# A change to a kernel

A Trainium2 kernel in raw Bass for eight cores. Each change is traced through the code before it is run; then its result is given, and at the end why.

## The inputs

From the reference program:

~~~python
D_MODEL = 1024
BATCH = 1
SEQ = 512
DEPTH = 1
CHUNK = 64
EPS = 1e-6
NEG_INF = -1e30
SSD_EXPAND = 2
D_SSD = SSD_EXPAND * D_MODEL
SSD_HEAD_DIM = 64
SSD_HEADS = D_SSD // SSD_HEAD_DIM
SSD_GROUPS = 4
SSD_STATE = 128
CONV_K = 4
CONV_DIM = D_SSD + 2 * SSD_GROUPS * SSD_STATE
ATTN_HEAD_DIM = 64
ATTN_HEADS = D_MODEL // ATTN_HEAD_DIM
ATTN_KV_HEADS = 4
ROPE_DIM = ATTN_HEAD_DIM // 4
ROPE_THETA = 500000.0
IDX_HEADS = 8
IDX_DIM = 64
DSA_MAX_TOPK = 256
QBLOCK = 128
IN_SIZES = (D_SSD, CONV_DIM, SSD_HEADS,
            ATTN_HEADS * ATTN_HEAD_DIM, ATTN_KV_HEADS * ATTN_HEAD_DIM, ATTN_KV_HEADS * ATTN_HEAD_DIM,
            IDX_HEADS * IDX_DIM, IDX_DIM, IDX_HEADS,
            D_MODEL, D_MODEL)
IN_DIM = sum(IN_SIZES)
PEER_HEADS = 8
PEER_TOPK = 16
N_KEYS = 128
N_EXPERTS = N_KEYS * N_KEYS
PEER_DKEY = 128
PEER_BLOCK = 128
kernel_name = "hybrid_ssd_dsa_peer_adaln_block"
~~~

The reference program's inputs, by name, type and shape, before any split over the cores:

~~~text
x: float32 [1, 512, 1024]
c: float32 [1, 1024]
positions: int32 [1, 512]
w_ada: float32 [1, 1024, 6144]
b_ada: float32 [1, 6144]
g_norm1: float32 [1, 1024]
g_norm2: float32 [1, 1024]
w_in: float32 [1, 1024, 9320]
conv_w: float32 [1, 4, 3072]
conv_b: float32 [1, 3072]
dt_bias: float32 [1, 32]
a_log: float32 [1, 32]
d_skip: float32 [1, 32]
g_ssd: float32 [1, 2048]
q_norm_g: float32 [1, 64]
k_norm_g: float32 [1, 64]
w_ssd_br: float32 [1, 2048, 1024]
w_attn_br: float32 [1, 1024, 1024]
w_out: float32 [1, 1024, 1024]
w_peer_q: float32 [1, 1024, 1024]
peer_subkeys: float32 [1, 8, 2, 128, 64]
peer_u: float32 [1, 16384, 1024]
peer_v: float32 [1, 16384, 1024]
~~~

## The kernel

This version passes the check below. Parts that the changes do not touch are left out, as marked.

~~~python
from contextlib import ExitStack
from itertools import islice
import numpy as np
import concourse.bass as bass
from concourse import mybir
P = 128
CORES = 8
T, D = 512, 1024
OWN = T // CORES
OWN0 = T - OWN
NT, NK = T // P, D // P
EPS = 1e-6
BIG = 1e30
SSD_H, SSD_P, SSD_G, SSD_N = 32, 64, 4, 128
D_SSD = SSD_H * SSD_P
NY = D_SSD // P
GH = SSD_H // SSD_G
NX = (D_SSD + 2 * SSD_G * SSD_N) // P
CONV_K = 4
AH, KVH, DH = 16, 4, 64
HH = AH // 2
IH = 8
TOPK = 128
ROT = 8
ROPE_THETA = 500000.0
PH, PK, NKEYS = 8, 16, 128
QH = PH // 2
C_Z, C_XS, C_B, C_C, C_DT = 0, 2048, 4096, 4608, 5120
C_Q, C_K, C_QI, C_KI, C_WI, C_G = 5152, 6176, 6688, 7200, 7264, 7272
NSMALL = SSD_H + DH + IH
CW = 512
UW = 1024
RING = 8
AC = 512
THIRD = 2 * D
SLOTS = QH * PK
TWO_PI = 2 * np.pi
# ... lines 38 to 40 left out
MAGIC = 12582912.0
PI_F = 3.1415925
OWN_PRODUCTS = ("z0", "z1", "gs", "ga")
ROW_TILES = (3, 8, 12)
FIRST_ROUNDS = 5
ATTN0 = 6
TP_BANK = (2, 3, 4, 5, 6, 4, 5, 6, 7)
OUT_UNITS = [(n, j) for n in range(2) for j in (0, 2, 1, 3)]
# ... lines 49 to 56 left out
    tiles = iter([("b", j) for j in range(4)] + [(f"xs{b}", j) for b in range(SSD_G) for j in range(4)])
# ... lines 58 to 65 left out
SIDE = [("br_a", 7), ("out", OUT_UNITS[0][1]), ("out", OUT_UNITS[1][1])]
ALL_UNITS = unit_names()
UNITS = [u for u in ALL_UNITS if u not in SIDE]
UNIT_AT = {n: i for i, n in enumerate(UNITS)}
VEC_ORDER = {u: i for i, u in enumerate(u for u in UNITS if u[0] == "ada0")}
ROW_ORDER = {u: i for i, u in enumerate(u for u in UNITS if u[0] == "row")}
SPLIT = {u: i for i, u in enumerate(u for u in UNITS if u[0] == "b" or u[0].startswith("xs"))}
PE_UNITS = [u for u in ALL_UNITS if u not in SPLIT and u not in VEC_ORDER and u not in ROW_ORDER]
LAST = {u[0]: u for u in PE_UNITS}
PE_ORDER = {u: i for i, u in enumerate(u for u in PE_UNITS if LAST[u[0]] != u)}
class Steps:
    def __init__(self, eng, sem):
        self.eng, self.sem, self.n = eng, sem, 0
    def __call__(self, ins):
        ins.then_inc(self.sem, 1)
        self.n += 1
        return ins
    def wait(self, behind=0):
        if self.n > behind:
            self.eng.wait_ge(self.sem, self.n - behind)
def build(nc, A):
    F, R, U32, I32 = mybir.dt.float32, mybir.dt.float32r, mybir.dt.uint32, mybir.dt.int32
    ALU, ACT, AX = mybir.AluOpType, mybir.ActivationFunctionType, mybir.AxisListType
    BASE = 16512
    KB = 1024
    def at(name, shape, kb, dt=F):
        return nc.alloc_sbuf_tensor_at(name, shape, dt, offset=BASE + int(kb * KB))
    cpos = [64 * KB]
    def const(name, shape, dt=F):
        n = 4 * int(np.prod(shape[1:]))
        t = nc.alloc_sbuf_tensor_at(name, shape, dt, offset=BASE + cpos[0])
        cpos[0] += (n + 31) // 32 * 32
        assert cpos[0] <= 85 * KB, name
        return t
    hTh, hTl = at("hTh", [P, NK, T], 0, R), at("hTl", [P, NK, T], 16, R)
    ring = at("ring", [P, RING, UW], 32)
    ident, ones, tri, after = const("ident", [P, P]), const("ones", [P, P]), const("tri", [P, P]), const("after", [P, P])
# ... lines 103 to 114 left out
    wS, eacs = const("wS", [P, NT, SSD_H]), const("eacs", [P, SSD_H // 2])
    wi = const("wi", [P, IH // 2])
    side0 = nc.alloc_sbuf_tensor_at("side0", [P, UW], F, offset=BASE + cpos[0])
    dt, ad, w_small = const("dt", [P, NT, SSD_H]), const("ad", [P, NT, SSD_H]), const("w_small", [P, NK, NSMALL])
    sm = const("sm", [P, 96])
    xT = at("xT", [P, NK, T], 85)
# ... lines 121 to 139 left out
    kiT = at("kiT", [P, T], 175)
    qT = at("qT", [P, HH // 2, P], 173)
    qiT = at("qiT", [P, 2, P], 177)
    mb = at("mb", [P, T], 180)
    y = at("y", [P, D_SSD // 2], 182)
    z = at("z", [P, D_SSD // 2], 186)
    rr = at("rr", [P, SSD_H, OWN], 182)
    gs, ga = at("gs", [P, CW], 190), at("ga", [P, CW], 192)
    attn = at("attn", [P, HH * DH], 194)
    cacC = at("cacC", [P, SSD_G, OWN], 190)
    cC = at("cC", [P, SSD_G, OWN], 206)
    cbm = at("cbm", [P, SSD_G, OWN], 192)
    hsq = at("hsq", [P, NT * KVH + HH, DH], 196)
    rot = at("rot", [P, 4, 32, ROT], 202)
    spl = at("spl", [P, 4, P], 141)
    rl = at("rl", [P, 4, T], 149)
    sco, work = at("sco", [P, T], 196), at("work", [P, T], 198)
    selm, eqm, cum = at("selm", [P, T], 200), at("eqm", [P, T], 202), at("cum", [P, T], 204)
    pm, pexp, pts = at("pm", [P, 2, T], 196), at("pexp", [P, 2, T], 200), at("pts", [P, 2, NT, P], 109)
    ytmp, ysq = at("ytmp", [P, CW], 204), at("ysq", [P, CW], 204)
# ... lines 160 to 182 left out
    NB, OVER_RING = len(row_kb), len(row_kb) - RING
    ctx = ExitStack()
    with ctx:
        bank = [ctx.enter_context(nc.psum_tensor(f"bank{i}", [P, 512], F)) for i in range(8)]
        def sem(name):
            return ctx.enter_context(nc.semaphore(name))
# ... lines 189 to 194 left out
        late_in, row_mm, row_out, row_added = sem("late_in"), sem("row_mm"), sem("row_out"), sem("row_added")
        row_scaled, msh_done, h_scaled, h_hi = sem("row_scaled"), sem("msh_done"), sem("h_scaled"), sem("h_hi")
        h_lo, w_hi, w_lo = sem("h_lo"), sem("w_hi"), sem("w_lo")
        sq_done, sq_pair, ssq_done, mean_done = sem("sq_done"), sem("sq_pair"), sem("ssq_done"), sem("mean_done")
        root_done, h_ready = sem("root_done"), sem("h_ready")
        kv_done, kv_out, small_done, small_out = sem("kv_done"), sem("kv_out"), sem("small_done"), sem("small_out")
        qi_done, qi_out, q_done, q_out = sem("qi_done"), sem("qi_out"), sem("q_done"), sem("q_out")
        rope_arg, rope_done, k_ready, q_ready = sem("rope_arg"), sem("rope_done"), sem("k_ready"), sem("q_ready")
        dt_in, sp_act, sp_ln, ad_done = sem("dt_in"), sem("sp_act"), sem("sp_ln"), sem("ad_done")
        c_done, c_first, c_conv, c_ready = sem("c_done"), sem("c_first"), sem("c_conv"), sem("c_ready")
        tile_done, tile_first, conv_done, silu_done = sem("tile_done"), sem("tile_first"), sem("conv_done"), sem("silu_done")
        rr_done, suf_done, suf_exp, seg_done, seg_exp = sem("rr_done"), sem("suf_done"), sem("suf_exp"), sem("seg_done"), sem("seg_exp")
        cb_done, m_done, w_done = sem("cb_done"), sem("m_done"), sem("w_done")
        tp_done, tp_out = sem("tp_done"), sem("tp_out")
        ix_done, rl_done, ixs_done, fold_done, ixm_done = sem("ix_done"), sem("rl_done"), sem("ixs_done"), sem("fold_done"), sem("ixm_done")
        xt_done, xt_out, st_done, st_out, yo_done, y_out = sem("xt_done"), sem("xt_out"), sem("st_done"), sem("st_out"), sem("yo_done"), sem("y_out")
        own_done, own_out = sem("own_done"), sem("own_out")
        s_done, negmax, exp_done, pt_done = sem("s_done"), sem("negmax"), sem("exp_done"), sem("pt_done")
        pt_out, pv_done, attn_done = sem("pt_out"), sem("pv_done"), sem("attn_done")
# ... lines 214 to 224 left out
        block = ctx.enter_context(nc.Block())
        N_FIRST, N_CONSTS, N_LATE = 3, 16, 7
        product_done = {"kv": (kv_done, NT), "qi": (qi_done, 1), "q": (q_done, 1), "c": (c_done, 1),
                        "br_s": (brs_done, 1), "br_a": (bra_done, 1), "out": (o_done, 1)}
        for b, name in enumerate(OWN_PRODUCTS):
            product_done[name] = (own_done, b + 1)
        def unit(u):
            return side[SIDE.index(u)][:] if u in SIDE else ring[:, UNIT_AT[u] % RING]
        def wait_unit(eng, u):
            if u in SIDE:
                eng.wait_ge(side_in, 16 * len(SIDE))
                return
            i = UNIT_AT[u]
            eng.wait_ge(unit_in[i % RING], 16 * (i // RING + 1))
        def lo_hi(t, h):
            return t[64 * h:64 * h + 64]
        @block.sync
        def _(sp):
# ... lines 243 to 258 left out
            for k in range(0, NK, 4):
                sp.dma_start(xT[:, k:k + 4], x3[:, k:k + 4]).then_inc(x_in[k // 4], 16)
            for i in range(4):
                load(i)
# ... lines 263 to 274 left out
            def half_rows(t, n, r, done):
                for h in range(2):
                    sp.dma_start(lo_hi(t, h), A[n][2 * r + h:2 * r + h + 1, :].partition_broadcast(64)).then_inc(done, 16)
            half_rows(gssd, "g_ssd", 0, consts_in)
            half_rows(gt1, "b_rows", 0, consts_in)
# ... lines 280 to 302 left out
        def _(pool):
# ... lines 304 to 323 left out
            def low_part(u):
                m = SPLIT[u]
                pool.wait_ge(w_hi, m + 1)
                pool.tensor_tensor(wlo[m % 2][:], unit(u), whi[:, m % 2].bitcast(F), ALU.subtract).then_inc(w_lo, 1)
            for k in range(NK):
                pool.wait_ge(h_scaled, k + 1)
                pool.wait_ge(msh_done, k + 1)
                pool.tensor_tensor(xT[:, k], xT[:, k], msh[:, k % 2], ALU.add).then_inc(h_ready, 1)
            for k in range(NK):
                pool.wait_ge(h_hi, k + 1)
                pool.tensor_tensor(hTl[:, k], xT[:, k], hTh[:, k].bitcast(F), ALU.subtract).then_inc(h_lo, 1)
            for u in UNITS:
                if u in SPLIT:
                    low_part(u)
                elif u in ROW_ORDER:
                    row, k = u[1] // NK, u[1] % NK
                    if k == 0:
# ... lines 341 to 343 left out
                        else:
                            pool.wait_ge(mod_mm, NK // 2)
                        pool.tensor_scalar(ada[:], unit(u), cT[:, 0:1], 0.0, ALU.mult, ALU.add).then_inc(row_added, 1)
                    else:
                        pool.wait_ge(row_scaled, ROW_ORDER[u] - row)
                        pool.wait_ge(row_added, ROW_ORDER[u])
                        pool.tensor_tensor(ada[:], ada[:], unit(u), ALU.add).then_inc(row_added, 1)
            for n in range(2 * SLOTS):
                s = n % SLOTS
# ... lines 353 to 366 left out
        def _(act):
# ... lines 368 to 370 left out
            for k in range(NK):
                if k % 4 == 0:
                    act.wait_ge(x_in[k // 4], 16)
                act.activation(xsq[:, k], xT[:, k], ACT.Square).then_inc(sq_done, 1)
            act.wait_ge(consts_made, 1)
            act.wait_ge(ssq_done, 1)
            act.activation(rms[:, 0], bank[7][:], ACT.Sqrt, scale=1.0 / D, bias=eps[:]).then_inc(root_done, 1)
            def high_part(u):
                m = SPLIT[u]
                wait_unit(act, u)
                if m >= 2:
                    act.wait_ge(tile_done, m - 1)
                act.activation(whi[:, m % 2], unit(u), ACT.Copy).then_inc(w_hi, 1)
            tile_unit = list(SPLIT)
            for k in range(NK):
                act.wait_ge(mod_out, k // 2 + 1)
                if k >= 2:
                    act.wait_ge(h_ready, k - 1)
                act.activation(msh[:, k % 2], mask[:], ACT.Copy, scale=mod[:, k, 0:1]).then_inc(msh_done, 1)
            for k in range(NK):
                act.wait_ge(h_ready, k + 1)
                act.activation(hTh[:, k], xT[:, k], ACT.Copy).then_inc(h_hi, 1)
            act.activation(own_h[:], xT[:, :, OWN0:], ACT.Copy).then_inc(h_hi, 1)
            act.wait_ge(rope_arg, 2)
            act.activation(cosT[:], cosT[:], ACT.Sin).then_inc(rope_done, 1)
            act.activation(sinT[:], sinT[:], ACT.Sin).then_inc(rope_done, 1)
            for t in range(NT):
                act.wait_ge(kv_done, t + 1)
                act.activation(kk[:, t, 0:KVH].rearrange("p h d -> p (h d)"), bank[t][:, 0:256], ACT.Copy).then_inc(kv_out, 1)
                act.activation(vt[:, t], bank[t][:, 256:512], ACT.Copy).then_inc(kv_out, 1)
            sm4 = bank[4][:, 0:NT * 96].rearrange("p (t c) -> p t c", t=NT)
            act.wait_ge(small_done, 1)
            act.activation(dt[:], sm4[:, :, 0:SSD_H], ACT.Copy).then_inc(small_out, 1)
            act.activation(kk[:, :, KVH], sm4[:, :, SSD_H:96], ACT.Copy).then_inc(small_out, 1)
            act.wait_ge(mean_done, 1)
            act.activation(sm[:, 32:48], sm[:, 0:16], ACT.Sqrt).then_inc(root_done, 1)
            act.wait_ge(qi_done, 1)
            act.activation(qq[:, HH:].rearrange("p h d -> p (h d)"), bank[5][:, 0:256], ACT.Copy).then_inc(qi_out, 1)
            act.activation(wi[:], bank[5][:, 256:260], ACT.Copy, scale=float(IH ** -0.5)).then_inc(qi_out, 1)
            act.wait_ge(dt_in, 1)
            act.activation(spl[:, 0], spl[:, 1], ACT.Exp, scale=-1.0).then_inc(sp_act, 1)
            act.activation(alog[:], alog[:], ACT.Exp).then_inc(sp_act, 1)
            act.wait_ge(sp_ln, 1)
            act.activation(spl[:, 2], spl[:, 2], ACT.Ln).then_inc(sp_act, 1)
            act.wait_ge(q_done, 1)
            act.activation(qq[:, 0:HH].rearrange("p h d -> p (h d)"), bank[6][:], ACT.Copy).then_inc(q_out, 1)
            act.wait_ge(mean_done, 2)
            act.activation(sm[:, 48:56], sm[:, 16:24], ACT.Sqrt).then_inc(root_done, 1)
            high_part(tile_unit[0])
            high_part(tile_unit[1])
            act.wait_ge(c_done, 1)
            for f in range(SSD_G):
                m = NX - SSD_G + f
                act.activation(cacC[:, f], bank[7][:, f * P + 64:f * P + P], ACT.Identity, scale=convw[:, m, 3:4],
                               bias=convb[:, m:m + 1]).then_inc(c_first, 1)
            def first_tap(n):
                m = NY + n if n < 4 else n - 4
                act.wait_ge(tile_done, n + 1)
                if n >= 2:
                    act.wait_ge(silu_done, n - 1)
                act.activation(cacc[:, n % 2], bank[n % 2][:], ACT.Identity, scale=convw[:, m, 3:4],
                               bias=convb[:, m:m + 1]).then_inc(tile_first, 1)
                if 0 < n < len(tile_unit) - 2:
                    high_part(tile_unit[n + 2])
            def silu(n):
                act.wait_ge(conv_done, n + 1)
                if n >= 6:
                    act.wait_ge(xt_done, n - 5)
                act.activation(bT[:, n] if n < 4 else xsl[:, n % 2], cacc[:, n % 2], ACT.Silu).then_inc(silu_done, 1)
            tp_dst = [kT[:, 0], kT[:, 1], kiT[:], qT[:].rearrange("p j c -> p (j c)"), qiT[:].rearrange("p j c -> p (j c)")]
            tp_dst += [btok[:, k].rearrange("p g n -> p (g n)") for k in range(NT)]
            def tp_evac(n):
                act.wait_ge(tp_done, n + 1)
                w = 256 if n == 4 else 512
                act.activation(tp_dst[n], bank[TP_BANK[n]][:, 0:w], ACT.Copy).then_inc(tp_out, 1)
            for n in range(3):
                tp_evac(n)
            act.wait_ge(c_conv, SSD_G)
            act.activation(cC[:], cacC[:], ACT.Silu).then_inc(c_ready, 1)
            first_tap(0)
# ... lines 451 to 459 left out
                silu(n)
            def scaled_row(j):
                if j % NK:
                    wait_unit(act, ("row", j))
                    act.activation(unit(("row", j)), unit(("row", j)), ACT.Copy, scale=cT[:, j % NK:j % NK + 1]).then_inc(row_scaled, 1)
            scaled_row(1)
            act.wait_ge(suf_done, 1)
            act.activation(wS[:, 0:3].rearrange("p t h -> p (t h)"), bank[2][:, 0:96], ACT.Exp).then_inc(suf_exp, 1)
            act.activation(wS[0:64, 3], bank[2][0:64, 96:128], ACT.Exp).then_inc(suf_exp, 1)
            act.activation(eacs[:], bank[3][:, 0:16], ACT.Exp).then_inc(suf_exp, 1)
            act.wait_ge(ixs_done, 1)
            for g in range(SSD_G):
                act.wait_ge(seg_done, g + 1)
                act.activation(mT[64:128, GH * g:GH * g + GH].rearrange("p h l -> p (h l)"), bank[4 + g][64:128, :],
                               ACT.Exp).then_inc(seg_exp, 1)
            def state_copy(g):
                act.wait_ge(st_done, g + 1)
                if g:
                    act.wait_ge(yo_done, g)
                act.activation(st[:], bank[5][:], ACT.Copy).then_inc(st_out, 1)
            def y_square(g):
                p0 = slice(64 * (g // 2), 64 * (g // 2) + 64)
                act.wait_ge(yz_done, g + 1)
                if g:
                    act.wait_ge(ysq_done, g)
                act.activation(ysq[p0], y[p0, CW * (g % 2):CW * (g % 2) + CW], ACT.Square,
                               accum_out=sm[p0, 64 + g:65 + g]).then_inc(ysq_done, 1)
            def y_sqrt(g):
                p0 = slice(64 * (g // 2), 64 * (g // 2) + 64)
                act.wait_ge(ysq_done, g + 1)
                act.activation(sm[p0, 72 + g:73 + g], sm[p0, 64 + g:65 + g], ACT.Sqrt, scale=1.0 / CW, bias=eps[p0]).then_inc(root_done, 1)
            def y_transposed(g):
                act.wait_ge(yt_done, g + 1)
                act.activation(yT[:, 4 * g:4 * g + 4].rearrange("p j t -> p (j t)"), bank[6][:, 0:256], ACT.Copy).then_inc(yt_out, 1)
            def own_product(i):
                dst = (z[:, 0:CW], z[:, CW:], gs[:], ga[:])[i]
                act.wait_ge(own_done, i + 1)
                act.activation(dst, bank[3][:], ACT.Silu if i < 2 else ACT.Sigmoid).then_inc(own_out, 1)
            for t in range(NY):
# ... lines 499 to 505 left out
                if a == HH + 1:
                    act.wait_ge(quarters_done, 1)
                    act.activation(attnT[:].rearrange("p j c -> p (j c)"), bank[4][:], ACT.Copy).then_inc(quarters_out, 1)
                if t and t % 4 == 0:
                    own_product(t // 4 - 1)
# ... lines 511 to 516 left out
                if 0 <= a < HH:
                    act.wait_ge(pt_done, a + 1)
                    if a >= 2:
                        act.wait_ge(pv_done, a - 1)
                    act.activation(pts[:, a % 2].rearrange("p t c -> p (t c)"), bank[4][:], ACT.Copy).then_inc(pt_out, 1)
                if t >= 5 and t % 4 == 1:
                    state_copy((t - 5) // 4)
# ... lines 524 to 535 left out
            for i in range(2):
                act.wait_ge(quarters_done, 2 + i)
                act.activation(mgT[:, 2 * i:2 * i + 2].rearrange("p j c -> p (j c)"), bank[(5, 3)[i]][:, 256 * i:256 * i + 256],
                               ACT.Copy).then_inc(quarters_out, 1)
            for i in range(2):
                act.wait_ge(x1_done, i + 1)
# ... lines 542 to 545 left out
            for i in range(2):
                act.wait_ge(quarters_done, 4 + i)
                act.activation(h2T[:, 2 * i:2 * i + 2].rearrange("p j c -> p (j c)"), bank[(5, 7)[i]][:, 256 * i:256 * i + 256],
                               ACT.Copy).then_inc(quarters_out, 1)
            for j in range(QH):
                act.wait_ge(pq_done, j + 1)
                act.activation(pq[:, j * P:(j + 1) * P], bank[j][:, 0:P], ACT.Copy).then_inc(pq_out, 1)
                act.wait_ge(pqt_done, j + 1)
                act.activation(pqT[:, j], bank[4 + j % 2][:, 0:P], ACT.Copy).then_inc(pqt_out, 1)
                act.wait_ge(sc_done, j + 1)
                act.activation(sc[:, j, 0], bank[6][:, 0:NKEYS], ACT.Copy).then_inc(sc_out, 1)
                act.activation(sc[:, j, 1], bank[7][:, 0:NKEYS], ACT.Copy).then_inc(sc_out, 1)
            act.wait_ge(h2f_done, 1)
            for h in range(2):
                act.activation(h2[:, CW * h:CW * h + CW], bank[h][:], ACT.Copy).then_inc(h2_out, 1)
            def best_exp(j):
                act.wait_ge(idx_ready, 2 * j + 2)
                act.activation(gex[:, PK * j:PK * j + PK], sv[:, j], ACT.Exp, bias=gsm[:, j, 0:1],
                               accum_out=gsm[:, j, 1:2]).then_inc(gexp_done, 1)
            def gelu(j):
                act.wait_ge(dot_done, PK * j + PK)
                act.activation(gel[:, PK * j:PK * j + PK], dots[:, PK * j:PK * j + PK], ACT.Gelu).then_inc(gelu_done, 1)
# ... lines 568 to 579 left out
        def _(dve):
            step = Steps(dve, dve_step)
            def do(ins):
                step(ins)
                step.wait()
# ... lines 585 to 603 left out
            def h_tiles(n):
                ks = slice(2 * n, 2 * n + 2)
                dve.wait_ge(mod_mm, n + 1)
                do(dve.tensor_tensor(mod[:, ks], bank[5 + n % 2][:, 0:4].rearrange("p (k i) -> p k i", i=2), bada[:, ks], ALU.add))
                dve.sem_inc(mod_out, 1)
                do(dve.scalar_tensor_tensor(a1[:, ks], mod[:, ks, 1], 1.0, g1[:, ks], ALU.add, ALU.mult))
                for k in (2 * n, 2 * n + 1):
                    dve.scalar_tensor_tensor(xT[:, k], xT[:, k], a1[:, k:k + 1], rms[:, 1], ALU.mult, ALU.mult).then_inc(h_scaled, 1)
            dve.wait_ge(cond_done, 1)
            ada_unit(0, 0)
# ... lines 614 to 643 left out
            NKH = NT * KVH
# ... lines 645 to 661 left out
            def rope(blocks):
# ... lines 663 to 673 left out
                step.wait()
            dve.wait_ge(kv_out, 2 * NT)
            head_norm([(kk[:, t, 0:KVH], KVH * t) for t in range(NT)], 0, NKH, kg)
            dve.wait_ge(rope_done, 2)
# ... lines 678 to 687 left out
            do(dve.scalar_tensor_tensor(r_, w_, -1.0, v_, ALU.add, ALU.add))
            dve.sem_inc(sp_ln, 1)
            dve.wait_ge(sp_act, 3)
            do(dve.tensor_tensor(w_, w_, v_, ALU.add))
            do(dve.tensor_tensor(w_, w_, u_, ALU.mult))
            do(dve.reciprocal(r_, r_))
            do(dve.tensor_tensor(w_, w_, r_, ALU.mult))
            do(dve.scalar_tensor_tensor(dt[:], dt[:], 0.0, w_, ALU.max, ALU.add))
            do(dve.tensor_tensor(dt[:], dt[:], maskt[:].unsqueeze(2).to_broadcast([P, NT, SSD_H]), ALU.mult))
            do(dve.scalar_tensor_tensor(ad[:], dt[:], -1.0, alog[:].unsqueeze(1).to_broadcast([P, NT, SSD_H]), ALU.mult, ALU.mult))
            dve.sem_inc(ad_done, 1)
            dve.tensor_tensor(rr[64:128], tri[64:128, 64:128].unsqueeze(1).to_broadcast([64, SSD_H, OWN]),
                              ad[64:128, 3].unsqueeze(2).to_broadcast([64, SSD_H, OWN]), ALU.mult).then_inc(rr_done, 1)
            dve.wait_ge(q_out, 1)
            head_norm([(qq[:, 0:HH], NKH)], NKH, HH, qg)
            dve.wait_ge(qi_out, 2)
            rope([(qq[:], NT, (KVH + 1) * NT)])
            dve.sem_inc(q_ready, 1)
            for f in range(SSD_G):
                m = NX - SSD_G + f
                dve.wait_ge(c_first, SSD_G)
                for k in range(1, CONV_K):
                    ins = dve.scalar_tensor_tensor(cacC[:, f], bank[7][:, f * P + 64 - k:f * P + P - k],
# ... lines 711 to 715 left out
            def conv(n):
                m = NY + n if n < 4 else n - 4
                dve.wait_ge(tile_first, n + 1)
                for k in range(1, CONV_K):
                    ins = dve.scalar_tensor_tensor(cacc[:, n % 2, k:], bank[n % 2][:, 0:T - k], convw[:, m, 3 - k:4 - k],
                                                   cacc[:, n % 2, k:], ALU.mult, ALU.add)
                    if k < CONV_K - 1:
                        do(ins)
                    else:
                        ins.then_inc(conv_done, 1)
            def index_scores():
                for n in range(4):
                    dve.wait_ge(rl_done, n + 1)
                    if n == 0:
                        ins = dve.tensor_scalar(sco[:], rl[:, 0], wi[:, 0:1], None, ALU.mult)
                    else:
                        ins = dve.scalar_tensor_tensor(sco[:], rl[:, n], wi[:, n:n + 1], sco[:], ALU.mult, ALU.add)
                    do(ins)
                dve.sem_inc(ixs_done, 1)
            def index_mask():
                dve.wait_ge(fold_done, 1)
                do(dve.tensor_tensor(sco[:], bank[6][:], mask[:], ALU.mult))
                dve.sem_inc(ixm_done, 1)
                do(dve.tensor_scalar(work[:], mask[:], -1.0, BIG, ALU.add, ALU.mult))
                do(dve.tensor_tensor(sco[:], sco[:], work[:], ALU.add))
            def top_rounds(a, b):
                for r in range(a, b):
                    src = sco if r == 0 else work
                    do(dve.max(sm[:, 0:8], src[:]))
                    if r < TOPK // 8 - 1:
                        do(dve.match_replace(work[:], sm[:, 0:8], src[:], -3e38))
            def select():
                do(dve.tensor_scalar(selm[:], sco[:], sm[:, 7:8], 0.0, ALU.is_gt, ALU.add, accum_out=sm[:, 8:9]))
                do(dve.tensor_scalar(eqm[:], sco[:], sm[:, 7:8], None, ALU.is_equal))
                do(dve.tensor_tensor_scan(cum[:], eqm[:], eqm[:], 0.0, ALU.add, ALU.max))
                do(dve.tensor_scalar(sm[:, 9:10], sm[:, 8:9], -1.0, float(TOPK), ALU.mult, ALU.add))
                do(dve.scalar_tensor_tensor(cum[:], cum[:], sm[:, 9:10], eqm[:], ALU.is_le, ALU.mult))
                do(dve.tensor_tensor(selm[:], selm[:], cum[:], ALU.add))
                do(dve.tensor_scalar(mb[:], selm[:], -1.0, BIG, ALU.add, ALU.mult))
                do(dve.tensor_scalar(eqm[:], mask[:], -1.0, BIG, ALU.add, ALU.mult))
                do(dve.tensor_tensor(mb[:], mb[:], eqm[:], ALU.min))
            def mod_row(row, b, n):
                dve.wait_ge(row_mm, n)
                dve.tensor_tensor(row[:], bank[b][:], row[:], ALU.add).then_inc(row_out, 1)
            conv(0)
            index_scores()
            conv(1)
            conv(2)
            index_mask()
            top_rounds(0, 2)
            conv(3)
            top_rounds(2, FIRST_ROUNDS)
            dve.wait_ge(suf_exp, 3)
            step(dve.tensor_tensor(wS[:, 0:3], wS[:, 0:3], dt[:, 0:3], ALU.mult))
            step(dve.tensor_tensor(wS[0:64, 3], wS[0:64, 3], dt[0:64, 3], ALU.mult))
            step(dve.tensor_copy(wS[64:128, 3], dt[64:128, 3]))
            step.wait()
            dve.sem_inc(w_done, 1)
            def own_pairs():
                dve.wait_ge(cb_done, 1)
                do(dve.tensor_tensor(cbm[64:128], bank[2][64:128, P:P + SSD_G * OWN].rearrange("p (g l) -> p g l", g=SSD_G),
                                     tri[64:128, 64:128].unsqueeze(1).to_broadcast([64, SSD_G, OWN]), ALU.mult))
                for g in range(SSD_G):
                    dve.wait_ge(seg_exp, g + 1)
                    m8 = mT[64:128, GH * g:GH * g + GH]
                    dve.tensor_tensor(m8, m8, cbm[64:128, g].unsqueeze(1).to_broadcast([64, GH, OWN]), ALU.mult).then_inc(m_done, 1)
# ... lines 782 to 797 left out
            def group(g):
                p0 = slice(64 * (g // 2), 64 * (g // 2) + 64)
                return p0, slice(CW * (g % 2), CW * (g % 2) + CW), [sm[p0, c + g:c + g + 1] for c in (64, 68, 72, 76)]
            def y_in(g):
                p0, c, _ = group(g)
                q = g % 2
                dve.wait_ge(yo_done, g + 1)
                do(dve.tensor_tensor(ytmp[p0].rearrange("p (h d) -> p h d", d=SSD_P), bank[5][p0].rearrange("p (h d) -> p h d", d=SSD_P),
                                     eacs[p0, GH * q:GH * q + GH].unsqueeze(2).to_broadcast([64, GH, SSD_P]), ALU.mult))
                do(dve.tensor_tensor(y[p0, c], bank[6][p0], ytmp[p0], ALU.add))
                dve.sem_inc(y_out, 1)
                dve.wait_ge(own_out, q + 1)
                dve.tensor_tensor(y[p0, c], y[p0, c], z[p0, c], ALU.mult).then_inc(yz_done, 1)
            def y_norm(g):
                p0, c, (ss, ms, rt, rs) = group(g)
                dve.wait_ge(root_done, g + 4)
                do(dve.reciprocal(rs, rt))
                dve.scalar_tensor_tensor(y[p0, c], y[p0, c], rs, gssd[p0, c], ALU.mult, ALU.mult).then_inc(yn_done, 1)
            def attention_out():
                dve.wait_ge(exp_done, HH)
                do(dve.reciprocal(sm[:, 32:40], sm[:, 24:32]))
                dve.wait_ge(pv_done, HH)
                dve.tensor_tensor(attn[:].rearrange("p (e j d) -> p e j d", e=2, j=4), bank[7][:].rearrange("p (e j d) -> p e j d", e=2, j=4),
                                  sm[:, 32:40].rearrange("p (j e) -> p e j", e=2).unsqueeze(3).to_broadcast([P, 2, 4, DH]),
                                  ALU.mult).then_inc(attn_done, 1)
# ... lines 823 to 912 left out
            def products(j):
                if j == 0:
                    dve.wait_ge(h2_out, 2)
                for s in range(PK * j, PK * j + PK):
                    dve.wait_ge(row_in[s % NB], 16 * (s // NB + 1))
                    r = rows[s % NB][:]
                    dve.tensor_tensor_reduce(out=r, in0=r, in1=h2[:], scale=1.0, scalar=0.0, op0=ALU.mult, op1=ALU.add,
                                             accum_out=dots[:, s:s + 1]).then_inc(dot_done, 1)
            def weights(j):
                c = slice(PK * j, PK * j + PK)
                dve.wait_ge(gexp_done, j + 1)
                do(dve.reciprocal(gsm[:, j, 2:3], gsm[:, j, 1:2]))
                dve.wait_ge(gelu_done, j + 1)
                dve.scalar_tensor_tensor(coef[:, c], gel[:, c], gsm[:, j, 2:3], gex[:, c], ALU.mult, ALU.mult).then_inc(coef_done, 1)
# ... lines 927 to 942 left out
        def _(pe):
# ... lines 944 to 948 left out
            def mod_row(r, b):
                pe.wait_ge(row_added, NK * (r + 1))
                for h in range(2):
                    ins = pe.matmul(lo_hi(bank[b], h), ones[:, 0:64], ada[:, CW * h:CW * h + CW], start=True, stop=True)
                ins.then_inc(row_mm, 1)
            def free(name, j, ins):
                ins.then_inc(product_done[name][0] if LAST[name] == (name, j) else unit_used, 1)
            def pair(name, j, units, lhs, b, width=CW):
                wait_unit(pe, (name, j))
                n = UW // (2 * width)
                w = unit((name, j)).rearrange("p (k h c) -> p k h c", k=n, h=2)
                for a in range(n):
                    k = n * (j % units) + a
                    for h in range(2):
                        ins = pe.matmul(lo_hi(b, h)[:, 0:width], lhs(k), w[:, a, h], start=(k == 0), stop=(k == n * units - 1))
                free(name, j, ins)
            own = lambda k: xT[:, k, OWN0:T]
            def mod_cols(n):
                pe.wait_ge(ada_used, 4 * n + 4)
                if n >= 2:
                    pe.wait_ge(mod_out, n - 1)
                for i in range(4):
                    ins = pe.matmul(bank[5 + n % 2][:, i:i + 1], acc[:, n % 2, i * P:(i + 1) * P], ones[:, 0:1], start=True, stop=True)
                ins.then_inc(mod_mm, 1)
            mod_cols(0)
            for k in range(NK):
                if k % 2 and k + 1 < NK:
                    mod_cols(k // 2 + 1)
                wait_unit(pe, ("kv", k // 2))
                w = unit(("kv", k // 2)).rearrange("p (k c) -> p k c", k=2)
                pe.wait_ge(h_ready, k + 1)
# ... lines 980 to 992 left out
            for h in range(2):
                for k in range(NK):
                    pe.matmul(lo_hi(bank[5], h)[:, 256:260], own(k), w_small[:, k, 96 + 4 * h:100 + 4 * h],
                              start=(k == 0), stop=(k == NK - 1))
            for j in range(4):
                pair("qi", j, 4, own, bank[5], 256)
            for j in range(8):
                pair("q", j, 8, own, bank[6])
            pe.wait_ge(root_done, 1)
            for f in range(SSD_G):
                wait_unit(pe, ("c", f))
                w = unit(("c", f)).rearrange("p (k c) -> p k c", k=NK)
                for k in range(NK):
                    ins = pe.matmul(bank[7][:, f * P + 60:(f + 1) * P], w[:, k], xT[:, k, OWN0 - 4:T], start=(k == 0), stop=(k == NK - 1))
                free("c", f, ins)
            def tile(n):
                if n >= 2:
                    pe.wait_ge(conv_done, n - 1)
                if n == 0:
                    pe.wait_ge(h_lo, NK)
                pe.wait_ge(w_lo, n + 1)
                hi, lo = (w.rearrange("p (k c) -> p k c", k=NK) for w in (whi[:, n % 2], wlo[n % 2][:]))
                for k in range(NK):
                    for i, (w, a) in enumerate(((hi, hTh), (hi, hTl), (lo, hTh))):
                        ins = pe.matmul(bank[n % 2][:], w[:, k], a[:, k], start=(k == 0 and i == 0), stop=(k == NK - 1 and i == 2))
                ins.then_inc(tile_done, 1)
            def prep_t(n):
                o = bank[TP_BANK[n]]
                if n == 2:
                    for t in range(NT):
                        for e in range(2):
                            ins = pe.matmul(lo_hi(o, e)[:, t * P:(t + 1) * P], kk[:, t, KVH], ident[:], start=True, stop=True)
                elif n < 5:
                    for i in range((4, 4, 0, 4, 2)[n]):
                        src = kk[:, i, 2 * n:2 * n + 2] if n < 2 else qq[:, 2 * i:2 * i + 2] if n == 3 else qq[:, HH + 2 * i:HH + 2 * i + 2]
                        ins = pe.transpose(o[:, i * P:(i + 1) * P], src.rearrange("p h d -> p (h d)"), ident[:])
                else:
                    pe.wait_ge(seg_exp, n - 4)
                    for g in range(SSD_G):
                        ins = pe.transpose(o[:, g * P:(g + 1) * P], bT[:, g, (n - 5) * P:(n - 4) * P], ident[:])
                ins.then_inc(tp_done, 1)
            pe.wait_ge(kv_out, 2 * NT)
            pe.wait_ge(small_out, 2)
            pe.wait_ge(k_ready, 1)
            for n in range(3):
                prep_t(n)
            tile(0)
            pe.wait_ge(q_ready, 1)
            pe.wait_ge(qi_out, 2)
            prep_t(3)
            prep_t(4)
            pe.wait_ge(tp_out, 5)
            for n in range(4):
                e = slice(64 * (n % 2), 64 * (n % 2) + 64)
                for h in range(2):
                    ins = pe.matmul(lo_hi(bank[2 + n], h), qiT[e, n // 2, 64 * h:64 * h + 64], kiT[e], start=True, stop=True)
                ins.then_inc(ix_done, 1)
            tile(1)
            pe.wait_ge(c_conv, SSD_G)
            pe.wait_ge(rl_done, 4)
            tile(2)
            pe.wait_ge(ixs_done, 1)
            pe.matmul(bank[6][:], fold[:], sco[:], start=True, stop=True).then_inc(fold_done, 1)
            tile(3)
            pe.wait_ge(ad_done, 1)
            for t in range(NT):
                rows_, o = (64 if t == 3 else P), bank[2][0:64 if t == 3 else P, SSD_H * t:SSD_H * t + SSD_H]
                for u in range(t, NT):
                    n = 64 if u == 3 else P
                    pe.matmul(o, (after if u == t else ones)[0:n, 0:rows_], ad[0:n, u], start=(u == t), stop=(u == NT - 1))
            for h in range(2):
                ins = pe.matmul(lo_hi(bank[3], h)[:, 0:16], tri[64:128, 64:128], ad[64:128, 3, 16 * h:16 * h + 16],
                                start=True, stop=True)
            ins.then_inc(suf_done, 1)
            pe.wait_ge(rr_done, 1)
            pe.wait_ge(ixm_done, 1)
            for g in range(SSD_G):
                pe.matmul(bank[4 + g][64:128, :], after[64:128, 64:128], rr[64:128, GH * g:GH * g + GH].rearrange("p h l -> p (h l)"),
                          start=True, stop=True).then_inc(seg_done, 1)
            def x_t(n):
                pe.wait_ge(silu_done, 4 + n + 1)
                if n:
                    pe.wait_ge(xt_out, n)
                else:
                    pe.wait_ge(m_done, 1)
                for t in range(NT):
                    ins = pe.transpose(bank[2][:, t * P:(t + 1) * P], xsl[:, n % 2, t * P:(t + 1) * P], ident[:])
                ins.then_inc(xt_done, 1)
            def state(g):
                pe.wait_ge(xt_out, 4 * g + 4)
                if g:
                    pe.wait_ge(y_out, g)
                else:
                    pe.wait_ge(tp_out, 9)
                for t in range(NT):
                    n = 64 if t == 3 else P
                    ins = pe.matmul(bank[5][:], btok[0:n, t, g], xdec[0:n, t], start=(t == 0), stop=(t == NT - 1))
                ins.then_inc(st_done, 1)
# ... lines 1091 to 1103 left out
            def y_t(g):
                p0 = slice(64 * (g // 2), 64 * (g // 2) + 64)
                pe.wait_ge(yn_done, g + 1)
                for f in range(4):
                    c = CW * (g % 2) + P * f
                    ins = pe.transpose(bank[6][:, OWN * f:OWN * f + OWN], y[p0, c:c + P], ident[p0, p0])
                ins.then_inc(yt_done, 1)
            def scores(n):
                if n:
                    pe.wait_ge(pt_out, n)
                else:
                    pe.wait_ge(tp_out, 9)
                e = slice(64 * (n % 2), 64 * (n % 2) + 64)
                for h in range(2):
                    ins = pe.matmul(lo_hi(bank[4], h), qT[e, n // 2, 64 * h:64 * h + 64], kT[e, h], start=True, stop=True)
                ins.then_inc(s_done, 1)
            def weights_t(n):
                pe.wait_ge(exp_done, n + 1)
                for t in range(NT):
                    ins = pe.transpose(bank[4][:, t * P:(t + 1) * P], pexp[:, n % 2, t * P:(t + 1) * P], ident[:])
                ins.then_inc(pt_done, 1)
            def values(n):
                pe.wait_ge(pt_out, n + 1)
                e, j = n % 2, n // 2
                for h in range(2):
                    o = lo_hi(bank[7], h)[:, (4 * e + j) * DH:(4 * e + j + 1) * DH]
                    kv = 2 * h + e
                    for t in range(NT):
                        ins = pe.matmul(o, pts[:, n % 2, t, 64 * h:64 * h + 64], vt[:, t, kv * DH:(kv + 1) * DH],
                                        start=(t == 0), stop=(t == NT - 1))
                ins.then_inc(pv_done, 1)
            def quarters(o, src, js=range(4)):
                for j in js:
                    ins = pe.transpose(o[:, j * P:(j + 1) * P], src[:, j * P:(j + 1) * P], ident[:])
                ins.then_inc(quarters_done, 1)
            def by_quarter(x):
                return lambda k: x[:, k % 4, 64 * (k // 4):64 * (k // 4) + 64]
            for t in range(NY):
                a, g = t - ATTN0, (t - 5) // 4
                if 0 <= a < HH:
                    scores(a)
                tile(4 + t)
                if t == 0:
                    pe.wait_ge(silu_done, 4)
                    pe.wait_ge(c_ready, 1)
                    pe.wait_ge(suf_exp, 3)
                    for i in range(SSD_G):
                        ins = pe.matmul(bank[2][64:128, P + i * OWN:P + (i + 1) * OWN], bT[:, i, OWN0:T], cC[:, i], start=True, stop=True)
                    ins.then_inc(cb_done, 1)
                if t == 1:
                    for n in range(5, 9):
                        prep_t(n)
                if 0 <= a < HH:
                    weights_t(a)
                if t >= 5 and t % 4 == 1:
# ... lines 1159 to 1214 left out
            def query(j, i):
                wait_unit(pe, ("pq", 2 * j + i))
                w = unit(("pq", 2 * j + i)).rearrange("p (k h c) -> p k h c", k=4, h=2)
                for a in range(4):
                    k = 4 * (a // 2) + 2 * i + a % 2
                    for h in range(2):
                        ins = pe.matmul(lo_hi(bank[j], h)[:, 0:P], by_quarter(h2T)(k), w[:, a, h], start=(k == 0), stop=(k == NK - 1))
                if i:
                    ins.then_inc(pq_done, 1)
            def query_t(j):
                pe.wait_ge(pq_out, j + 1)
                pe.transpose(bank[4 + j % 2][:, 0:P], pq[:, j * P:(j + 1) * P], ident[:]).then_inc(pqt_done, 1)
            def key_scores(j):
                pe.wait_ge(pqt_out, j + 1)
                if j:
                    pe.wait_ge(sc_out, 2 * j)
                for e in range(2):
                    k = slice(64 * e, 64 * e + 64)
                    for h in range(2):
                        ins = pe.matmul(lo_hi(bank[6 + e], h)[:, 0:NKEYS], pqT[k, j, 64 * h:64 * h + 64], subk[k, QH * h + j],
                                        start=True, stop=True)
                ins.then_inc(sc_done, 1)
# ... lines 1237 to 1265 left out
def lay_out(inp):
    a = {k: np.asarray(v) for k, v in inp.items()}
    col = lambda v: np.ascontiguousarray(v.reshape(-1, P).T)
    w_in = a["w_in"][0]
    def block(w):
        return [w[256 * j:256 * j + 256].reshape(2, P, CW).transpose(1, 0, 2).reshape(P, UW) for j in range(NK // 2)]
    def tiles(w):
        return [w[:, P * j:P * j + P].reshape(NK, P, P).transpose(1, 0, 2).reshape(P, UW) for j in range(4)]
    def pair(lo, hi):
        width = lo.shape[1]
        n = UW // (2 * width)
        w = np.stack([lo, hi], axis=1)
        return [w[n * P * j:n * P * (j + 1)].reshape(n, P, 2, width).transpose(1, 0, 2, 3).reshape(P, UW)
                for j in range(w.shape[0] // (n * P))]
    def halves(w):
        n = w.shape[1] // 2
        return pair(w[:, :n], w[:, n:])
    order = [4 * e + j for j in range(4) for e in range(2)]
    wq = w_in[:, C_Q:C_Q + AH * DH].reshape(D, 2, HH, DH)[:, :, order].reshape(D, AH * DH)
    cols = lambda c, n=CW: w_in[:, c:c + n]
    parts = {"kv": block(cols(C_K)), "qi": halves(cols(C_QI)), "q": halves(wq), "c": tiles(cols(C_C)), "b": tiles(cols(C_B)),
             "gs": halves(cols(C_G, D)), "ga": halves(cols(C_G + D, D)), "br_s": halves(a["w_ssd_br"][0]),
             "br_a": halves(a["w_attn_br"][0]), "out": [u for i in range(2) for u in pair(*(a["w_out"][0][:, c + 256 * i:c + 256 * i + 256] for c in (0, CW)))]}
    heads = a["w_peer_q"][0].reshape(2, 2, 2, P, 2, QH, P).transpose(5, 1, 3, 0, 2, 4, 6)
    parts["pq"] = [heads[j, i].reshape(P, UW) for j in range(QH) for i in range(2)]
    for b in range(SSD_G):
        parts[f"xs{b}"] = tiles(cols(C_XS + CW * b))
    for i in range(2):
        parts[f"z{i}"] = pair(cols(C_Z + CW * i), cols(C_Z + D + CW * i))
    w_ada = a["w_ada"][0]
# ... lines 1296 to 1317 left out
        at = np.zeros(T, pos.dtype)
# ... lines 1319 to 1327 left out
def kernel(**inputs):
    import concourse.bacc as bacc
    from concourse.bass_utils import run_bass_kernel_spmd
    maps = lay_out(inputs)
    nc = bacc.Bacc("TRN2", target_bir_lowering=False, num_devices=CORES)
    aps = {n: nc.dram_tensor(n, v.shape, mybir.dt.from_np(v.dtype), kind="ExternalInput").ap() for n, v in maps[0].items()}
    aps["out"] = nc.dram_tensor("out", (P, CW), mybir.dt.float32, kind="ExternalOutput").ap()
    build(nc, aps)
    r = run_bass_kernel_spmd(nc, maps, core_ids=list(range(CORES)))
    outs = [r.results[c]["out"].reshape(2, OWN, CW).transpose(1, 0, 2).reshape(OWN, D) for c in range(CORES)]
    return np.ascontiguousarray(np.concatenate(outs))[None]
~~~

## The check

Each version is built for the chip and then run in the instruction-level simulator with its race detector on. The run must end, and the outputs must be finite and agree with the reference within bounds. A version can fail by a data race, a semaphore race, a deadlock, NaN or inf, wrong values, a read of memory that it has not written, or a refusal by the build. The simulator fills memory that was never written with NaN and refuses most reads of bytes that still belong to an earlier tile.

## Change 1, to the kernel above

~~~diff
--- before.py
+++ after.py
@@ -146,7 +146,9 @@
     rr = at("rr", [P, SSD_H, OWN], 182)
     gs, ga = at("gs", [P, CW], 190), at("ga", [P, CW], 192)
     attn = at("attn", [P, HH * DH], 194)
+    ctok = at("ctok", [P, CW], 192)
     cacC = at("cacC", [P, SSD_G, OWN], 190)
+    adz = at("adz", [P, 2 * NT - 1, SSD_H], 143)
     cC = at("cC", [P, SSD_G, OWN], 206)
     cbm = at("cbm", [P, SSD_G, OWN], 192)
     hsq = at("hsq", [P, NT * KVH + HH, DH], 196)
@@ -201,6 +203,7 @@
         qi_done, qi_out, q_done, q_out = sem("qi_done"), sem("qi_out"), sem("q_done"), sem("q_out")
         rope_arg, rope_done, k_ready, q_ready = sem("rope_arg"), sem("rope_done"), sem("k_ready"), sem("q_ready")
         dt_in, sp_act, sp_ln, ad_done = sem("dt_in"), sem("sp_act"), sem("sp_ln"), sem("ad_done")
+        ctok_out, c_tp = sem("ctok_out"), sem("c_tp")
         c_done, c_first, c_conv, c_ready = sem("c_done"), sem("c_first"), sem("c_conv"), sem("c_ready")
         tile_done, tile_first, conv_done, silu_done = sem("tile_done"), sem("tile_first"), sem("conv_done"), sem("silu_done")
         rr_done, suf_done, suf_exp, seg_done, seg_exp = sem("rr_done"), sem("suf_done"), sem("suf_exp"), sem("seg_done"), sem("seg_exp")
@@ -414,11 +417,13 @@
             act.activation(spl[:, 2], spl[:, 2], ACT.Ln).then_inc(sp_act, 1)
             act.wait_ge(q_done, 1)
             act.activation(qq[:, 0:HH].rearrange("p h d -> p (h d)"), bank[6][:], ACT.Copy).then_inc(q_out, 1)
+            act.wait_ge(c_done, 1)
+            act.activation(ctok[:], bank[1][:], ACT.Copy).then_inc(ctok_out, 1)
             act.wait_ge(mean_done, 2)
             act.activation(sm[:, 48:56], sm[:, 16:24], ACT.Sqrt).then_inc(root_done, 1)
             high_part(tile_unit[0])
             high_part(tile_unit[1])
-            act.wait_ge(c_done, 1)
+            act.wait_ge(c_tp, 1)
             for f in range(SSD_G):
                 m = NX - SSD_G + f
                 act.activation(cacC[:, f], bank[7][:, f * P + 64:f * P + P], ACT.Identity, scale=convw[:, m, 3:4],
@@ -466,7 +471,8 @@
             act.wait_ge(suf_done, 1)
             act.activation(wS[:, 0:3].rearrange("p t h -> p (t h)"), bank[2][:, 0:96], ACT.Exp).then_inc(suf_exp, 1)
             act.activation(wS[0:64, 3], bank[2][0:64, 96:128], ACT.Exp).then_inc(suf_exp, 1)
-            act.activation(eacs[:], bank[3][:, 0:16], ACT.Exp).then_inc(suf_exp, 1)
+            for h in range(2):
+                act.activation(lo_hi(eacs, h), lo_hi(bank[3], h)[:, 96 + 16 * h:112 + 16 * h], ACT.Exp).then_inc(suf_exp, 1)
             act.wait_ge(ixs_done, 1)
             for g in range(SSD_G):
                 act.wait_ge(seg_done, g + 1)
@@ -694,7 +700,10 @@
             do(dve.tensor_tensor(w_, w_, r_, ALU.mult))
             do(dve.scalar_tensor_tensor(dt[:], dt[:], 0.0, w_, ALU.max, ALU.add))
             do(dve.tensor_tensor(dt[:], dt[:], maskt[:].unsqueeze(2).to_broadcast([P, NT, SSD_H]), ALU.mult))
+            step(dve.memset(adz[:, NT - 1:], 0.0))
             do(dve.scalar_tensor_tensor(ad[:], dt[:], -1.0, alog[:].unsqueeze(1).to_broadcast([P, NT, SSD_H]), ALU.mult, ALU.mult))
+            step(dve.tensor_copy(adz[:, 0:NT - 1], ad[:, 0:NT - 1]))
+            do(dve.tensor_copy(adz[0:64, NT - 1], ad[0:64, NT - 1]))
             dve.sem_inc(ad_done, 1)
             dve.tensor_tensor(rr[64:128], tri[64:128, 64:128].unsqueeze(1).to_broadcast([64, SSD_H, OWN]),
                               ad[64:128, 3].unsqueeze(2).to_broadcast([64, SSD_H, OWN]), ALU.mult).then_inc(rr_done, 1)
@@ -765,7 +774,7 @@
             top_rounds(0, 2)
             conv(3)
             top_rounds(2, FIRST_ROUNDS)
-            dve.wait_ge(suf_exp, 3)
+            dve.wait_ge(suf_exp, 4)
             step(dve.tensor_tensor(wS[:, 0:3], wS[:, 0:3], dt[:, 0:3], ALU.mult))
             step(dve.tensor_tensor(wS[0:64, 3], wS[0:64, 3], dt[0:64, 3], ALU.mult))
             step(dve.tensor_copy(wS[64:128, 3], dt[64:128, 3]))
@@ -999,12 +1008,14 @@
             for j in range(8):
                 pair("q", j, 8, own, bank[6])
             pe.wait_ge(root_done, 1)
-            for f in range(SSD_G):
-                wait_unit(pe, ("c", f))
-                w = unit(("c", f)).rearrange("p (k c) -> p k c", k=NK)
-                for k in range(NK):
-                    ins = pe.matmul(bank[7][:, f * P + 60:(f + 1) * P], w[:, k], xT[:, k, OWN0 - 4:T], start=(k == 0), stop=(k == NK - 1))
-                free("c", f, ins)
+            pe.wait_ge(kv_out, 4)
+            for j in range(NK // 2):
+                wait_unit(pe, ("c", j))
+                w = unit(("c", j)).rearrange("p (k c) -> p k c", k=2)
+                for a in range(2):
+                    k = 2 * j + a
+                    ins = pe.matmul(bank[1][:], xT[:, k, T - P:T], w[:, a], start=(k == 0), stop=(k == NK - 1))
+                free("c", j, ins)
             def tile(n):
                 if n >= 2:
                     pe.wait_ge(conv_done, n - 1)
@@ -1036,6 +1047,10 @@
             pe.wait_ge(k_ready, 1)
             for n in range(3):
                 prep_t(n)
+            pe.wait_ge(ctok_out, 1)
+            for f in range(SSD_G):
+                ins = pe.transpose(bank[7][:, f * P:(f + 1) * P], ctok[:, f * P:(f + 1) * P], ident[:])
+            ins.then_inc(c_tp, 1)
             tile(0)
             pe.wait_ge(q_ready, 1)
             pe.wait_ge(qi_out, 2)
@@ -1055,13 +1070,11 @@
             pe.matmul(bank[6][:], fold[:], sco[:], start=True, stop=True).then_inc(fold_done, 1)
             tile(3)
             pe.wait_ge(ad_done, 1)
-            for t in range(NT):
-                rows_, o = (64 if t == 3 else P), bank[2][0:64 if t == 3 else P, SSD_H * t:SSD_H * t + SSD_H]
-                for u in range(t, NT):
-                    n = 64 if u == 3 else P
-                    pe.matmul(o, (after if u == t else ones)[0:n, 0:rows_], ad[0:n, u], start=(u == t), stop=(u == NT - 1))
+            for u in range(NT):
+                pe.matmul(bank[2][:, 0:P], (ones if u else after)[:], adz[:, u:u + NT].rearrange("p t h -> p (t h)"),
+                          start=(u == 0), stop=(u == NT - 1))
             for h in range(2):
-                ins = pe.matmul(lo_hi(bank[3], h)[:, 0:16], tri[64:128, 64:128], ad[64:128, 3, 16 * h:16 * h + 16],
+                ins = pe.matmul(lo_hi(bank[3], h)[:, 0:P], tri[64:128, 64:128], ad[64:128].rearrange("p t h -> p (t h)"),
                                 start=True, stop=True)
             ins.then_inc(suf_done, 1)
             pe.wait_ge(rr_done, 1)
@@ -1146,7 +1159,7 @@
                 if t == 0:
                     pe.wait_ge(silu_done, 4)
                     pe.wait_ge(c_ready, 1)
-                    pe.wait_ge(suf_exp, 3)
+                    pe.wait_ge(suf_exp, 4)
                     for i in range(SSD_G):
                         ins = pe.matmul(bank[2][64:128, P + i * OWN:P + (i + 1) * OWN], bT[:, i, OWN0:T], cC[:, i], start=True, stop=True)
                     ins.then_inc(cb_done, 1)
@@ -1283,7 +1296,7 @@
     order = [4 * e + j for j in range(4) for e in range(2)]
     wq = w_in[:, C_Q:C_Q + AH * DH].reshape(D, 2, HH, DH)[:, :, order].reshape(D, AH * DH)
     cols = lambda c, n=CW: w_in[:, c:c + n]
-    parts = {"kv": block(cols(C_K)), "qi": halves(cols(C_QI)), "q": halves(wq), "c": tiles(cols(C_C)), "b": tiles(cols(C_B)),
+    parts = {"kv": block(cols(C_K)), "qi": halves(cols(C_QI)), "q": halves(wq), "c": block(cols(C_C)), "b": tiles(cols(C_B)),
              "gs": halves(cols(C_G, D)), "ga": halves(cols(C_G + D, D)), "br_s": halves(a["w_ssd_br"][0]),
              "br_a": halves(a["w_attn_br"][0]), "out": [u for i in range(2) for u in pair(*(a["w_out"][0][:, c + 256 * i:c + 256 * i + 256] for c in (0, CW)))]}
     heads = a["w_peer_q"][0].reshape(2, 2, 2, P, 2, QH, P).transpose(5, 1, 3, 0, 2, 4, 6)
~~~

### Trace

1. Hunks in order.
- `ctok` [P,512] at 192 KB and `adz` [P,7,32] at 143 KB are added.
- Semaphores `ctok_out` and `c_tp` are added.
- ACT copies bank 1 to `ctok` after `c_done`, and waits for `c_tp` before the C taps.
- `eacs` is filled by two ACT instructions, from bank 3 columns 96 to 127.
- DVE fills `adz` with one memset and two copies.
- The DVE wait on `suf_exp` goes 3 to 4, and so does the PE wait.
- The C product goes to bank 1, tokens by features, after `kv_out` 4.
- Four transposes of `ctok` go to bank 7.
- The suffix sums become four matmuls, and the `eacs` matmuls become 128 columns wide.
- `lay_out` uses `block` for "c".

2. C weights. `block` gives unit j rows 256j to 256j+255 as (2, P, CW) moved to P, (2, 512). PE views the unit as `"p (k c) -> p k c", k=2`, so `w[:, a]` is the 128 rows of k = 2j+a. For j=0, k is 0 and 1; for j=2, k is 4 and 5; for j=3, k is 6 and 7. Start is at k=0 and stop at k=7. The unit is 1024 words, equal to UW. Stationary `xT[:, k, 384:512]` is [128,128], moving is [128,512], and the output is 512 fp32, exactly one bank. The layout and the loop agree.

3. Counts for those units. There were four "c" units by f and there are four by j, since NK//2 = 4. `free("c", j, ins)` increments `unit_used` for j = 0, 1, 2 and `c_done` at `LAST["c"]`. `unit_names` is left out, but the names and the number used are unchanged. Ring accounting stays as it was.

4. Is bank 1 free when the C product starts? ACT's kv loop makes two increments per t on `kv_out`: t=0 gives 1, 2 and t=1 gives 3, 4. The value 4 is reached by `vt[:, 1]` from bank 1, and ACT is a strict FIFO, so both reads of bank 1 are done. Banks 2 and 3 may still be read, but they are other banks. Earlier kv writes to bank 1 are PE's own, in order. `pe.wait_ge(kv_out, 4)` closes it.

5. Who writes bank 1 next? `tile(1)` has no `conv_done` wait. PE has passed `pe.wait_ge(ctok_out, 1)` before `tile(0)`, so ACT's read of bank 1 is complete by then. `tile(0)` uses bank 0, drained under `kv_out` 8.

6. Transposes. Piece f takes `ctok[:, 128f:128f+128]` and writes bank 7 columns 128f to 128f+127, feature by token 384+column. The old form wrote columns 60 to 127 from `xT[:, k, 444:512]`, also token 384+column. ACT reads `f*P+64` onward and DVE reads `f*P+64-k`, k up to 3, so column 61 is the lowest; all are written. The fp32 transpose into PSUM has a 4-byte dtype. Bank 7 held the sum read by the first ACT `Sqrt`, covered by the kept `root_done` 1 wait. ACT and DVE reads come after `c_tp`, and DVE comes through `c_first`.

7. Can the new waits form a cycle? ACT: `q_out`, wait `c_done`, `ctok_out`, wait `mean_done` 2, `high_part` 0 and 1, wait `c_tp`. PE: C product needs `kv_out` 4 and units only; then `kv_out` 8, `small_out` 2, `k_ready`, `prep_t` 0 to 2, `ctok_out`, `c_tp`. `k_ready` comes from DVE after the K `head_norm` and `rope`, whose ACT partners `rope_done`, `kv_out` and the first `mean_done` root lie before ACT's `c_done` wait. `mean_done` 2 needs `q_out`, already issued. Is a C unit held up by a split unit that ACT now converts later? Reuse is eight units back and PE eats c before any tile; the exact list is left out. Nothing printed gives a cycle.

8. `ctok` bytes. It spans 192 to 194 KB. `cacC` is 190 to 191, `attn` 194 to 196, `hsq` 196 to 202, `z` ends at 190. It shares bytes with `ga` and `cbm`. DVE writes `cbm` after `cb_done`, a PE increment issued after the transposes; the Trainium skill's TensorE page says matmuls complete in program order, so those reads are over. `ga` waits for `own_done` 4, later still. Its ACT write also follows the DVE `cbm` uses through PE's later work. Tensors in the left-out allocation lines cannot be compared.

9. `adz` bytes. 7·32·4 = 896 bytes from 143 KB. `spl` takes 4·128·4 = 2048 bytes from 141 KB, ending exactly at 143. `rl` starts at 149. The other tenants of 143 to 144 KB are in lines left out, so this stays unjudged.

10. `adz` writes. `step(dve.memset(adz[:, 3:], 0.0))`, then `do(... ad ...)`, whose wait covers both. Then the copy of slots 0 to 2 reads finished `ad`, and the copy of `adz[0:64, 3]` overwrites finished zeros. The last `do` waits for both before `sem_inc(ad_done)`. The same-engine read-after-write that the VectorE page warns about is thus covered by semaphores. Contents: slots 0 to 2 are ad, slot 3 is ad in partitions 0 to 63 and zero above, slots 4 to 6 are zero.

11. Suffix matmuls. u=0: `after` with slots 0 to 3. u=1: `ones` with slots 1 to 4, so output t gets ad[t+1]. u=3: slots 3 to 6, so only t=0 gets ad[3]. Output t is after·ad[t] plus ones·ad[v] for v>t, the old sum. For t=3 the zero upper half replaces the K=64 slice. Partitions 64 to 127 of columns 96 to 127 are extra and ACT reads only `bank[2][0:64, 96:128]`. The slice 3:7 is within seven slots. One group covers 128 columns, so no bits are cleared midway.

12. `eacs`. Column t·32+head: t=3, head 16h gives 96+16h, matching `96 + 16 * h:112 + 16 * h`. Halves h go to partitions 64h on both sides, 16 columns. All four `ad` blocks in partitions 64 to 127 are written. Bank 3's index product was drained before `tile(2)` by `rl_done` 4.

13. `suf_exp` now totals 2+2 = 4. Both printed waits ask for 4; DVE reads `eacs` in `y_in` after that wait, and PE overwrites bank 2 (and later bank 3) after its own. No stale 3 remains in the printed text.

14. Forecast. No fault is found in arithmetic, counts or bank handover. The riskiest access is bank 1, reused between the kv copy and `tile(1)`; `pe.wait_ge(kv_out, 4)` and `pe.wait_ge(ctok_out, 1)` close it. What stays open is placement of `adz` and `ctok` against unprinted tensors. The version is expected to pass.

Verdict before the run: it passes the check (chance of passing: 82 in 100).

### Result

The version passed the check. It also gave the right result on a Trainium2 chip.

## Why change 1 passed

A near version read memory that it had not written, or went out of bounds:

~~~text
RuntimeError: Attempt to read data for sbuf tensor adz_123 (id: 80) accessed memory that's potentially conflicting with
  - rot_127 (line 92, 
~~~

From that version to this one:

~~~diff
--- before.py
+++ after.py
@@ -149,5 +149,5 @@
     ctok = at("ctok", [P, CW], 192)
     cacC = at("cacC", [P, SSD_G, OWN], 190)
-    adz = at("adz", [P, 2 * NT - 1, SSD_H], 202)
+    adz = at("adz", [P, 2 * NT - 1, SSD_H], 143)
     cC = at("cC", [P, SSD_G, OWN], 206)
     cbm = at("cbm", [P, SSD_G, OWN], 192)
~~~

The fragile place is where `adz` lives. DVE fills it before `dve.sem_inc(ad_done, 1)`, but PE reads it only after `tile(3)`, so its bytes must stay untouched across the Q rope in between.

The near version put it at 202 KB. There `rot`, `[P, 4, 32, ROT]`, takes 4·32·8·4 = 4096 bytes, 202 to 206 KB, and the 7·32·4 = 896 bytes of `adz` fall inside it. DVE runs `rope([(qq[:], NT, (KVH + 1) * NT)])` after filling `adz`. PE passes `pe.wait_ge(q_ready, 1)` before it reads `adz`, so on every schedule that rope has finished first. The body of `rope` is not printed, but the message names the pair: a read of `adz` against `rot`.

The passing line `adz = at("adz", [P, 2 * NT - 1, SSD_H], 143)` starts exactly where `spl` ends, since 4·128·4 = 2048 bytes from 141 KB, and stops before `rl` at 149 KB. The `ad_done` semaphore orders filling with reading. It does not protect bytes that another name rewrites in between. That rule comes from the code's offsets and from the message.

The trace in hindsight. The forecast was right. Steps 9 and 10 carried the part that could break, and step 4 closed bank 1. One clause is too narrow: step 7 says that the C product needs `kv_out` 4 and units only, but the printed `pe.wait_ge(root_done, 1)` also stands before it. ACT makes that increment before its kv copies, so the conclusion of step 7 is unchanged. Recounted: `adz` 896 bytes, `spl` ending at 143 KB, `kv_out` 4, `suf_exp` 2+2 = 4, and seven slots for `3:7`.

Step 9 left other tenants of 143 KB open because allocation lines are missing. The simulator pass settles that doubt for that run, and the chip gave the right result. Step 8 had the same gap for `ctok`, and its order between the `cbm` uses and the write of `ga` leaned on left-out calls. Step 7 leaned on the left-out unit list. The trace never named the rope that runs between filling and reading `adz`, the danger the near version shows.

To carry over. When a change adds a buffer at a hand-chosen offset, compute its byte range and list every buffer sharing it that is written between its fill and its last read; a semaphore between filler and reader does not keep a third writer out.
